# Short convolutions: the current-token tap taken straight from the projection's PSUM banks, with the buffer waits moved to match, and a later PE wait on the masked query-key product

A Trainium2 kernel in raw Bass, reviewed for correctness before it was run.

## The reference

~~~python
import jax, jax.numpy as jnp
from jax import lax
import numpy as np
D_MODEL = 1024
BATCH = 1
SEQ = 512
DEPTH = 1
N_META = 16
DN_HEADS = 8
DN_HEAD_DIM = 128
DN_WIDTH = DN_HEADS * DN_HEAD_DIM
DN_CONV = 4
CHUNK = 64
SC_WIDTH = D_MODEL
SC_CONV = 3
D_FF = -(-8 * D_MODEL // (3 * 256)) * 256
EPS = 1e-6
PROJ_WIDTHS = (DN_WIDTH, DN_WIDTH, DN_WIDTH, DN_WIDTH, DN_HEADS, DN_HEADS,
               SC_WIDTH, SC_WIDTH, SC_WIDTH, D_MODEL, D_MODEL)
IN_WIDTH = sum(PROJ_WIDTHS)
kernel_name = "hybrid_gdn_shortconv_meta_block"
def rms_norm(x, w):
    xf = x.astype(jnp.float32)
    y = xf * lax.rsqrt(jnp.mean(xf * xf, axis=-1, keepdims=True) + EPS)
    return (y * w.astype(jnp.float32)).astype(x.dtype)
def l2_normalize(x):
    xf = x.astype(jnp.float32)
    return xf * lax.rsqrt(jnp.sum(xf * xf, axis=-1, keepdims=True) + EPS)
def split_columns(t, widths):
    offs = np.cumsum(np.array(widths))[:-1].tolist()
    return jnp.split(t, offs, axis=-1)
def causal_depthwise_conv(x, w):
    k_len, ch = w.shape
    return lax.conv_general_dilated(
        x, w[:, None, :].astype(x.dtype), window_strides=(1,), padding=[(k_len - 1, 0)],
        dimension_numbers=('NWC', 'WIO', 'NWC'), feature_group_count=ch)
def chunk_gated_delta_rule(q, k, v, g, beta):
    bsz, seq_len, n_heads, dk = q.shape
    dv = v.shape[-1]
    pad = (-seq_len) % CHUNK
    n_chunks = (seq_len + pad) // CHUNK
    def front_pad(t):
        return jnp.pad(t, [(0, 0), (pad, 0)] + [(0, 0)] * (t.ndim - 2))
    def to_chunks(t):
        t = jnp.swapaxes(front_pad(t), 1, 2)
        return t.reshape(t.shape[:2] + (n_chunks, CHUNK) + t.shape[3:])
    q = to_chunks(q) * (dk ** -0.5)
    k = to_chunks(k)
    v = to_chunks(v)
    g = to_chunks(g)
    beta = to_chunks(beta)
    gc = jnp.cumsum(g, axis=-1)
    causal = jnp.tril(jnp.ones((CHUNK, CHUNK), dtype=bool))
    strict = jnp.tril(jnp.ones((CHUNK, CHUNK), dtype=bool), -1)
    decay = jnp.exp(jnp.where(causal, gc[..., :, None] - gc[..., None, :], -jnp.inf))
    k_beta = k * beta[..., None]
    v_beta = v * beta[..., None]
    a_mat = jnp.where(strict, jnp.einsum('bhncd,bhnsd->bhncs', k_beta, k) * decay, 0.0)
    eye = jnp.eye(CHUNK, dtype=a_mat.dtype)
    rhs = jnp.concatenate([v_beta, k_beta * jnp.exp(gc)[..., None]], axis=-1)
    sol = lax.linalg.triangular_solve(a_mat + eye, rhs, left_side=True, lower=True)
    u_val, w_cum = sol[..., :dv], sol[..., dv:]
    qk = jnp.einsum('bhncd,bhnsd->bhncs', q, k) * decay
    q_dec = q * jnp.exp(gc)[..., None]
    k_dec = k * jnp.exp(gc[..., -1:] - gc)[..., None]
    g_last = jnp.exp(gc[..., -1])
    def step(state, xs):
        q_i, k_i, u_i, w_i, qk_i, gl_i = xs
        v_new = u_i - jnp.einsum('bhcd,bhde->bhce', w_i, state)
        o_i = jnp.einsum('bhcd,bhde->bhce', q_i, state) + jnp.einsum('bhcs,bhse->bhce', qk_i, v_new)
        state = state * gl_i[..., None, None] + jnp.einsum('bhcd,bhce->bhde', k_i, v_new)
        return state, o_i
    xs = tuple(jnp.moveaxis(t, 2, 0) for t in (q_dec, k_dec, u_val, w_cum, qk, g_last))
    state0 = jnp.zeros((bsz, n_heads, dk, dv), dtype=jnp.float32)
    _, o = lax.scan(step, state0, xs)
    o = jnp.transpose(o, (1, 0, 3, 2, 4)).reshape(bsz, n_chunks * CHUNK, n_heads, dv)
    return o[:, pad:]
def hybrid_layer(h, norm1, w_in, conv_qkv, a_log, dt_bias, o_norm, w_dn_out, conv_sc,
                 w_sc_out, w_o, norm2, w_gate_up, w_down):
    bsz, seq_len, _ = h.shape
    xn = rms_norm(h, norm1)
    proj = xn @ w_in
    q, k, v, z, b_raw, a_raw, sc_c, sc_u, sc_b, gate_a, gate_b = split_columns(proj, PROJ_WIDTHS)
    qkv = jax.nn.silu(causal_depthwise_conv(jnp.concatenate([q, k, v], axis=-1), conv_qkv))
    q, k, v = jnp.split(qkv, 3, axis=-1)
    hd = (bsz, seq_len, DN_HEADS, DN_HEAD_DIM)
    q = l2_normalize(q.reshape(hd))
    k = l2_normalize(k.reshape(hd))
    v = v.reshape(hd).astype(jnp.float32)
    beta = jax.nn.sigmoid(b_raw.astype(jnp.float32))
    g = -jnp.exp(a_log.astype(jnp.float32)) * jax.nn.softplus(
        a_raw.astype(jnp.float32) + dt_bias.astype(jnp.float32))
    o = chunk_gated_delta_rule(q, k, v, g, beta)
    o = rms_norm(o, o_norm) * jax.nn.silu(z.reshape(hd).astype(jnp.float32))
    y_a = o.reshape(bsz, seq_len, DN_WIDTH).astype(h.dtype) @ w_dn_out
    y_b = (sc_b * causal_depthwise_conv(sc_c * sc_u, conv_sc)) @ w_sc_out
    mixed = jax.nn.sigmoid(gate_a) * y_a + jax.nn.sigmoid(gate_b) * y_b
    h = h + mixed @ w_o
    gt, up = jnp.split(rms_norm(h, norm2) @ w_gate_up, 2, axis=-1)
    return h + (jax.nn.silu(gt) * up) @ w_down
def setup_inputs(seed: int = 0) -> dict:
    key = jax.random.key(seed)
    ks = jax.random.split(key, 20)
    f32 = jnp.float32
    def nrm(k, shape, scale):
        return jax.random.normal(k, shape, f32) * scale
    def gain(k, shape):
        return 1.0 + 0.02 * jax.random.normal(k, shape, f32)
    dt = jnp.exp(jax.random.uniform(ks[5], (DEPTH, DN_HEADS), f32, np.log(1e-3), np.log(1e-1)))
    return {
        "x": nrm(ks[0], (BATCH, SEQ, D_MODEL), 1.0),
        "meta_tokens": nrm(ks[1], (N_META, D_MODEL), 1.0),
        "norm1": gain(ks[2], (DEPTH, D_MODEL)),
        "w_in": nrm(ks[3], (DEPTH, D_MODEL, IN_WIDTH), D_MODEL ** -0.5),
        "conv_qkv": nrm(ks[4], (DEPTH, DN_CONV, 3 * DN_WIDTH), DN_CONV ** -0.5),
        "a_log": jnp.log(jax.random.uniform(ks[6], (DEPTH, DN_HEADS), f32, 1.0, 16.0)),
        "dt_bias": dt + jnp.log(-jnp.expm1(-dt)),
        "o_norm": gain(ks[7], (DEPTH, DN_HEAD_DIM)),
        "w_dn_out": nrm(ks[8], (DEPTH, DN_WIDTH, D_MODEL), DN_WIDTH ** -0.5),
        "conv_sc": nrm(ks[9], (DEPTH, SC_CONV, SC_WIDTH), SC_CONV ** -0.5),
        "w_sc_out": nrm(ks[10], (DEPTH, SC_WIDTH, D_MODEL), SC_WIDTH ** -0.5),
        "w_o": nrm(ks[11], (DEPTH, D_MODEL, D_MODEL), D_MODEL ** -0.5),
        "norm2": gain(ks[12], (DEPTH, D_MODEL)),
        "w_gate_up": nrm(ks[13], (DEPTH, D_MODEL, 2 * D_FF), D_MODEL ** -0.5),
        "w_down": nrm(ks[14], (DEPTH, D_FF, D_MODEL), D_FF ** -0.5),
        "final_norm": gain(ks[15], (D_MODEL,)),
    }
def reference(x, meta_tokens, norm1, w_in, conv_qkv, a_log, dt_bias, o_norm, w_dn_out, conv_sc,
              w_sc_out, w_o, norm2, w_gate_up, w_down, final_norm):
    bsz = x.shape[0]
    meta = jnp.broadcast_to(meta_tokens[None].astype(x.dtype), (bsz, N_META, D_MODEL))
    h = jnp.concatenate([meta, x], axis=1)
    for layer in range(DEPTH):
        h = hybrid_layer(h, norm1[layer], w_in[layer], conv_qkv[layer], a_log[layer],
                         dt_bias[layer], o_norm[layer], w_dn_out[layer], conv_sc[layer],
                         w_sc_out[layer], w_o[layer], norm2[layer], w_gate_up[layer],
                         w_down[layer])
    return rms_norm(h, final_norm)[:, N_META:]
_drawn_inputs = setup_inputs
def setup_inputs(seed=0):
    import zlib
    import numpy as np
    out = dict(_drawn_inputs(seed))
    spreads = {}
    factors = {'norm1': 2.668, 'o_norm': 28.74, 'norm2': 13.072, 'final_norm': 8.188}
    for name, (base, spread) in spreads.items():
        noise = np.random.default_rng([zlib.crc32(name.encode()), seed]).standard_normal(out[name].shape)
        drawn = base * np.exp(spread * noise) if base else spread * noise
        out[name] = __import__('jax').numpy.asarray(drawn.astype(out[name].dtype))
    for name, factor in factors.items():
        out[name] = (out[name] * factor).astype(out[name].dtype)
    return out
~~~

## The kernel before

This version passed the check below.

Parts that the change does not touch are left out, as marked.

~~~python
from contextlib import ExitStack
import concourse.bass as bass
from concourse import mybir
D = 1024
T = 512
META = 16
L = META + T
HALF = L // 2
HEADS = 8
FF = 2816
KT = D // 128
FT = FF // 128
NJ = T // 128
EPS = 1e-6
LEVELS = [2, 4, 8, 16, 32, 64]
META_LEVELS = 3
WARM = 28
MASKED = LEVELS.index(32)
BLOCKS = [(kind, h) for h in range(HEADS) for kind in ("q", "k", "v", "z", "c", "u", "b")]
BLOCKS += [(kind, m) for m in range(KT) for kind in ("gb", "sc")]
BLOCKS += [("ga", 0)] + [x for m in range(KT - 1) for x in (("ga", m + 1), ("dn", m))] + [("dn", KT - 1)]
BLOCKS += [("wo", m) for m in range(KT)]
BLOCKS += [(kind, m) for m in range(FT) for kind in ("gate", "up")]
MAIN = len(BLOCKS)
DOWN = FT * KT // 8
STREAM = MAIN + DOWN
AT = {b: n for n, b in enumerate(BLOCKS)}
WIDE = ("q", "k", "v", "c", "u")
CONV = ("q", "k", "v", "u")
STEPS = 28
PRE = 20
DELTA_FROM = 4
NORM1, NORM2, NORMF = 0, 8, 16
CQKV = 24
CSC = CQKV + 24 * 4
ONORM = CSC + 8 * 3
ALOG = ONORM + 1
DTB = ALOG + 8
NSMALL = DTB + 8
CI, CTRI, CREV, CLEV = 0, 1, 2, 3
NCONST = CLEV + 1 + MASKED
EXP_LN_FROM = [AT["c", h] for h in range(HEADS)] + [AT["wo", 0], MAIN + 1]
GATES = [b for b in BLOCKS if b[0] in ("gb", "ga")]
DOWN_ENDS = {MAIN + (FT * m + FT - 1) // 8 + 1: m for m in range(KT)}
# ... lines 45 to 51 left out
def hybrid_block_kernel(nc, h_t, w_stream, w_ba, small, consts, out):
    f32 = mybir.dt.float32
    f32r = mybir.dt.float32r
    ALU = mybir.AluOpType
    ACT = mybir.ActivationFunctionType
    ctx = ExitStack()
    with ctx:
        def sem(name):
            return ctx.enter_context(nc.semaphore(name))
        def sb(name, shape, dt=f32, where=ctx):
            return where.enter_context(nc.sbuf_tensor(name, shape, dt))
        bank = [ctx.enter_context(nc.psum_tensor(f"bank{i}", [128, 512], f32)) for i in range(8)]
# ... lines 64 to 229 left out
        def wait_result_read(engine, kind, m):
            if kind in ("q", "k", "v"):
                engine.wait_ge(raw_ready, 3 * m + ("q", "k", "v").index(kind) + 1)
            elif kind in ("gb", "ga"):
                engine.wait_ge(ge_ready, gate_number(kind, m) + 1)
            else:
                engine.wait_ge({"z": zs_ready, "c": c_ready, "u": c_used, "b": yb_ready, "sc": mixb_ready, "dn": dn_gated,
                                "wo": h1_ready, "gate": tg_ready, "up": f_ready}[kind], m + 1)
        def wait_gate_used(engine, i):
# ... lines 239 to 242 left out
        def _(sp):
            for part in range(4):
                sp.dma_start(h_in[:, 2 * part:2 * part + 2, :], h_t[:, 2 * part:2 * part + 2, :]).then_inc(h_loaded[part], 16)
            sp.dma_start(sm[:, :], small[:, :]).then_inc(small_in, 16)
            for n in range(STREAM):
                if n == 2:
# ... lines 249 to 258 left out
        def _(pool):
            chain = [0]
            def link(ins):
                chain[0] += 1
                ins.then_inc(pool_chain, 1)
                pool.wait_ge(pool_chain, chain[0])
            def mult(to, a, b):
                return nc.gpsimd.tensor_tensor(to, a, b, ALU.mult)
            nc.gpsimd.memset(ones, 1.0).then_inc(ones_ready, 1)
# ... lines 268 to 271 left out
            nc.gpsimd.memset(alev[:, :, :, :].rearrange("p l j c -> p (l j c)"), 0.0).then_inc(zeroed, 1)
            def split_weights(n, half):
                at = slice(512 * half, 512 * half + 512)
                pool.wait_ge(whi_ready, 2 * n + half + 1)
                if n >= 2:
                    pool.wait_ge(block_done, n - 1)
# ... lines 278 to 281 left out
            for k in range(1, KT, 2):
                pool.wait_ge(xhi_ready, k + 1)
                nc.gpsimd.tensor_tensor(x_lo[:, k, :], xnf[k % 4], x_hi[:, k, :].bitcast(f32),
                                        ALU.subtract).then_inc(xlo_ready, 1)
            def level_mask(l):
                b = LEVELS[l]
# ... lines 288 to 328 left out
            def evacuate(n, kind, m):
# ... lines 330 to 332 left out
                if kind == "wo":
# ... lines 334 to 336 left out
                    else:
                        pool.wait_ge(sqa_ready, m)
                        nc.gpsimd.tensor_tensor(sqa[:, :], sqa[:, :], sqt[:, m % 2, :], ALU.add).then_inc(sqa_ready, 1)
                if kind == "up":
                    pool.wait_ge(fhi_ready, m + 1)
                    nc.gpsimd.tensor_tensor(f_lo[:, m, :], ff[:, :], f_hi[:, m, :].bitcast(f32), ALU.subtract).then_inc(flo_ready, 1)
            delta = delta_steps()
            for n in range(STREAM + 1):
# ... lines 345 to 357 left out
                else:
                    pool.wait_ge(sqf_ready, m)
                    nc.gpsimd.tensor_tensor(sqa[:, :], sqa[:, :], sqt[:, m % 2, :], ALU.add).then_inc(sqf_ready, 1)
        @block.scalar
        def _(act):
            chain = [0]
            def link(ins):
                chain[0] += 1
                ins.then_inc(act_chain, 1)
                act.wait_ge(act_chain, chain[0])
            def copy(to, x):
                return nc.scalar.activation(to, x, ACT.Copy)
            def inverse_root(to, sums, scale, eps_column):
                link(nc.scalar.activation(to, sums, ACT.Ln, scale=scale, bias=eps[:, eps_column:eps_column + 1]))
                return nc.scalar.activation(to, to, ACT.Exp, scale=-0.5)
            nc.scalar.preload_act_table_set("natural_log_exp_and_others")
            act.wait_ge(ones_ready, 1)
            copy(ones_r[:, :], ones).then_inc(ones_split, 1)
            nc.scalar.activation(zeros_r[:, :], ones, ACT.Copy, scale=0.0).then_inc(zeros_ready, 1)
            for k in range(KT):
                act.wait_ge(h_loaded[k // 2], 16)
                if k >= 4:
                    act.wait_ge(x_added, max(1, k - 4))
                nc.scalar.activation(xnf[k % 4], h_in[:, k, :], ACT.Square).then_inc(x_squared, 1)
            def split_weights(n, half):
                at = slice(512 * half, 512 * half + 512)
                act.wait_ge(w_in[n % 3], 16 * (n // 3 + 1))
# ... lines 385 to 405 left out
            def token_factors():
                act.wait_ge(ba_done, 1)
                ba = dbank[2][:, 0:16 * (NJ + 1)].rearrange("p (j c) -> p j c", c=16)
                nc.scalar.activation(beta[:, :, :], ba[:, :, 0:HEADS], ACT.Exp, scale=-1.0).then_inc(eb_ready, 1)
                act.wait_ge(small_in, 16)
                nc.scalar.activation(nea[:, :], sm[:, ALOG:ALOG + HEADS], ACT.Exp).then_inc(eb_ready, 1)
                act.wait_ge(az_ready, 1)
                link(nc.scalar.activation(ga2[:, :, :], ga1[:, :, :], ACT.Abs))
                link(nc.scalar.activation(ga2[:, :, :], ga2[:, :, :], ACT.Exp, scale=-1.0))
                nc.scalar.activation(ga2[:, :, :], ga2[:, :, :], ACT.Ln, bias=1.0).then_inc(ln_ready, 1)
            def token_decays():
# ... lines 417 to 422 left out
                nc.scalar.activation(ga1[:, 1:, :].bitcast(f32r), cums[:, 0:32].rearrange("p (j c) -> p j c", c=HEADS), ACT.Copy)
                nc.scalar.activation(gc[0:META, 0, :], cums[0:META, 96:104], ACT.Copy)
                nc.scalar.activation(erev[0:META, 0, :], cums[0:META, 104:112], ACT.Exp).then_inc(exps_ready, 1)
            def delta_steps():
                for h in range(-1, HEADS):
                    nxt = h + 1
                    for step in range(0 if h >= 0 else PRE, STEPS):
                        if step == 1:
                            act.wait_ge(k_turned, h + 1)
                            for to, factor, first in ((kbe, be, 0), (kdec, erev, 1)):
                                for j in range(NJ):
                                    ins = nc.scalar.activation(to[:, j, :], dbank[0][:, 128 * j:128 * (j + 1)], ACT.Copy,
                                                               scale=factor[:, first + j, h:h + 1])
                            ins.then_inc(kd_ready, 1)
                        if step == 4:
# ... lines 438 to 455 left out
                        if step == 15:
                            act.wait_ge(w_done, h + 1)
                            nc.scalar.activation(flat(nwt), dbank[0][:, :], ACT.Copy, scale=-1.0).then_inc(nwt_ready, 1)
                        if step == 21 and nxt < HEADS:
                            act.wait_ge(km_sums, nxt + 1)
# ... lines 461 to 471 left out
                        if nxt < HEADS:
                            if step == 20:
                                act.wait_ge(qkv_ready, 3 * nxt + 2)
                                nc.scalar.activation(sqm[:, :], qkv[:, 1, 0:META], ACT.Square).then_inc(km_squared, 1)
                                link(nc.scalar.activation(flat(xd), qkv[:, 0, META:L], ACT.Square))
                                copy(flat(qo_hi), flat(xd)).then_inc(q_squared, 1)
                            if step == 21:
                                act.wait_ge(qkv_ready, 3 * nxt + 2)
                                link(nc.scalar.activation(flat(am), qkv[:, 1, META:L], ACT.Square))
                                copy(flat(k_hi), flat(am)).then_inc(k_squared, 1)
# ... lines 482 to 484 left out
                            if step == 24:
                                act.wait_ge(k_sums, nxt + 1)
                                act.wait_ge(km_copied, nxt + 1)
                                inverse_root(sqm[:, :], sqm[:, :], 1.0, 0)
                                inverse_root(flat(am), dbank[2][:, :], 1.0, 0).then_inc(k_root, 1)
                            if step == 24:
                                act.wait_ge(mdif_ready, nxt + 1)
                                nc.scalar.activation(mx[:, :], mx[:, :], ACT.Exp, scale=-1.0).then_inc(mx_ready, 1)
                            if step == 25:
                                copy(cols4(tm[:, :, :], 1, 1), const_cols(ident, 1, 1)).then_inc(tm_set, 1)
                                act.wait_ge(dif_ready, nxt + 1)
                                xtn = flat(xt[:, nxt % 2, :, :])
                                nc.scalar.activation(xtn, xtn, ACT.Exp, scale=-1.0).then_inc(xd_ready, 1)
                                nc.scalar.activation(flat(eg), dbank[1][:, :], ACT.Exp).then_inc(egc_ready, 1)
                        if h >= 0:
                            if step == 27:
                                act.wait_ge(o_sums, h + 1)
                                inverse_root(flat(osq), dbank[2][:, :], 1.0, 1).then_inc(o_root, 1)
                                act.wait_ge(ogf_ready, h + 1)
                                copy(og_hi[:, h, :], flat(xd)).then_inc(oghi_ready, 1)
                        yield
            def evacuate(n, kind, m):
                p = big[n % 2]
                act.wait_ge(block_done, n + 1)
                if kind in ("q", "k", "v"):
                    c = conv_number(kind, m)
                    if c >= 2:
                        act.wait_ge(conv_ready, c - 1)
                    else:
                        act.wait_ge(zeroed, 1)
                    copy(raw[:, c % 2, 3:3 + HALF], p[0][:, 0:HALF])
                    copy(raw[:, c % 2, 3 + HALF:3 + L], p[1][:, 0:HALF]).then_inc(raw_ready, 1)
                if kind == "c":
                    if m:
                        act.wait_ge(yblo_ready, m)
                    copy(cbuf[:, 0:HALF], p[0][:, 0:HALF])
                    copy(cbuf[:, HALF:L], p[1][:, 0:HALF]).then_inc(c_ready, 1)
                if kind == "z":
                    if m >= 2:
                        act.wait_ge(oglo_ready, m - 1)
                    nc.scalar.activation(zs[:, m % 2, :], p[0][:, :], ACT.Silu).then_inc(zs_ready, 1)
                if kind in ("gb", "ga"):
                    i = gate_number(kind, m)
                    if i >= 2:
                        wait_gate_used(act, i - 2)
                    else:
                        act.wait_ge(qdec_ready, HEADS)
                    nc.scalar.activation(egate[:, i % 2, :], p[0][:, :], ACT.Sigmoid).then_inc(ge_ready, 1)
                if kind == "gate" and m == 0:
                    act.wait_ge(h_sums, 1)
                    inverse_root(rs2[:, :], dbank[0][:, :], 1.0 / D, 0).then_inc(rs2_ready, 1)
                yield
                if kind in ("b", "dn"):
                    i = m if kind == "b" else KT + m
                    act.wait_ge(yb_ready, i + 1)
                    copy(yb_hi[:, m, :], ybf).then_inc(ybhi_ready, 1)
                if kind == "wo":
                    act.wait_ge(h1_ready, m + 1)
                    nc.scalar.activation(og_hi[:, m, :], h1[:, m, :], ACT.Copy,
                                         scale=sm[:, NORM2 + m:NORM2 + m + 1]).then_inc(hnhi_ready, 1)
                    if m >= 2:
                        act.wait_ge(sqa_ready, m - 1)
# ... lines 547 to 555 left out
            def silu(kind, h):
                i = ("q", "k", "v").index(kind)
                c = conv_number(kind, h)
                act.wait_ge(conv_ready, c + 1)
                if h:
                    act.wait_ge(qdec_ready, h)
                    act.wait_ge(qk_done, h)
                nc.scalar.activation(qkv[:, i, :], cv[:, c % 2, :], ACT.Silu).then_inc(qkv_ready, 1)
            delta = delta_steps()
            for n in range(STREAM + 1):
                chores = evacuate(n - 1, *BLOCKS[n - 1]) if 1 <= n <= MAIN else iter(())
                for q in range(4):
# ... lines 568 to 574 left out
                    if n >= DELTA_FROM:
                        next(delta, None)
                    next(chores, None)
                    if q in (1, 2) and n + 1 < STREAM and not weights_first and not weights_at_once:
                        split_weights(n + 1, q - 1)
# ... lines 580 to 599 left out
        def _(dve):
            chain = [0]
            def link(ins):
                chain[0] += 1
                ins.then_inc(dve_chain, 1)
                dve.wait_ge(dve_chain, chain[0])
            def mult(to, a, b):
                return nc.vector.tensor_tensor(to, a, b, ALU.mult)
            for k in range(1, KT):
                dve.wait_ge(x_squared, k + 1)
                if k > 1:
                    dve.wait_ge(x_added, k - 1)
                nc.vector.tensor_tensor(sums1, xnf[0] if k == 1 else sums1, xnf[k % 4], ALU.add).then_inc(x_added, 1)
            dve.wait_ge(small_in, 16)
            link(nc.vector.tensor_scalar(on_scaled[:, :], sm[:, ONORM:ONORM + 1], float(128) ** 0.5, None, ALU.mult))
            dve.wait_ge(rs1_ready, 1)
            for k in range(KT + 2):
                if k < KT:
                    if k >= 4:
                        dve.wait_ge(xlo_ready if k % 2 else xlo_even, k // 2 - 1)
                    nc.vector.scalar_tensor_tensor(xnf[k % 4], h_in[:, k, :], sm[:, NORM1 + k:NORM1 + k + 1], rs1[:, :],
                                                   ALU.mult, ALU.mult).then_inc(xn_ready, 1)
                if k >= 2 and k % 2 == 0:
                    dve.wait_ge(xhi_ready, k - 1)
                    nc.vector.tensor_tensor(x_lo[:, k - 2, :], xnf[(k - 2) % 4], x_hi[:, k - 2, :].bitcast(f32),
                                            ALU.subtract).then_inc(xlo_even, 1)
            dve.wait_ge(wba_hi_ready, 1)
            nc.vector.tensor_tensor(wba_lo[:, :, :].rearrange("p k c -> p (k c)"), wba[:, :],
                                    wba_hi[:, :, :].rearrange("p k c -> p (k c)").bitcast(f32), ALU.subtract).then_inc(wba_ready, 1)
            def token_factors():
# ... lines 630 to 632 left out
                dtb = sm[:, DTB:DTB + HEADS].unsqueeze(1).broadcast_to([128, NJ + 1, HEADS])
                nc.vector.tensor_tensor(ga1[:, :, :], ba[:, :, HEADS:16], dtb, ALU.add).then_inc(az_ready, 1)
                dve.wait_ge(eb_ready, 2)
                link(nc.vector.tensor_scalar(beta[:, :, :], beta[:, :, :], 1.0, None, ALU.add))
# ... lines 637 to 648 left out
            def delta_steps():
# ... lines 650 to 652 left out
                for h in range(-1, HEADS):
                    nxt = h + 1
                    for step in range(0 if h >= 0 else PRE, STEPS):
# ... lines 656 to 674 left out
                        if step == 2:
                            dve.wait_ge(qk_done, h + 1)
                            dve.wait_ge(xt_ready, h + 1)
                            xth = flat(xt[:, h % 2, :, :])
                            mult(xth, dbank[3][:, :], xth).then_inc(qkt_ready, 1)
                        if 4 <= step <= 14 and step % 2 == 0:
                            l = (step - 4) // 2
# ... lines 682 to 708 left out
                        if 17 <= step <= 21 and step % 2 and h >= 0:
# ... lines 710 to 712 left out
                            nc.vector.scalar_tensor_tensor(state[:, :], state[:, :], etot[:, j, h:h + 1], mbank[:, 0:128],
                                                           ALU.mult, ALU.add).then_inc(state_ready, 1)
                        if step == 25 and h >= 0:
                            dve.wait_ge(o_squared, h + 1)
# ... lines 717 to 731 left out
                            if step == 24:
                                dve.wait_ge(q_root, nxt + 1)
                                nc.vector.scalar_tensor_tensor(qkv[:, 0, META:L], qkv[:, 0, META:L], float(128) ** -0.5, flat(xd),
                                                               ALU.mult, ALU.mult).then_inc(q_ready, 1)
                                dve.wait_ge(gc_spread, nxt + 1)
                                link(nc.vector.tensor_tensor(xtn, chunks(dbank[1]), per_chunk(gc, nxt, 1), ALU.subtract))
                                nc.vector.scalar_tensor_tensor(flat(xtn), flat(xtn), -1.0, flat(xtn), ALU.mult,
                                                               ALU.max).then_inc(dif_ready, 1)
                            if step == 25:
                                dve.wait_ge(k_root, nxt + 1)
                                mult(qkv[:, 1, 0:META], qkv[:, 1, 0:META], sqm[:, :])
                                mult(qkv[:, 1, META:L], qkv[:, 1, META:L], flat(am)).then_inc(k_ready, 1)
                                dve.wait_ge(xd_ready, nxt + 1)
                                dve.wait_ge(k_ready, nxt + 1)
                                mult(am[:, :, :], xtn, per_chunk(beta, nxt, 1)).then_inc(xb_ready, 1)
                                mult(xtn, xtn, all_chunks(tri)).then_inc(xt_ready, 1)
                            if step == 26:
                                dve.wait_ge(v_turned, nxt + 1)
                                mult(vb[:, :, :], chunks(dbank[0]), per_chunk(beta, nxt, 1)).then_inc(vb_ready, 1)
                        if step == 27 and h >= 0:
                            if nxt < HEADS:
                                dve.wait_ge(q_ready, nxt + 1)
                            dve.wait_ge(o_root, h + 1)
                            link(nc.vector.scalar_tensor_tensor(flat(xd), dbank[3][:, :], on_scaled[:, 0:1], flat(osq), ALU.mult,
                                                                ALU.mult))
                            dve.wait_ge(zs_ready, h + 1)
                            mult(flat(xd), flat(xd), zs[:, h % 2, :]).then_inc(ogf_ready, 1)
                        yield
            def convolve(c, first_column, taps):
                to, x = cv[:, c % 2, :], raw[:, c % 2, :]
                n = taps.shape[1]
                for j in range(n):
                    xj = x[:, first_column + j:first_column + j + L]
                    if j == 0:
                        ins = nc.vector.tensor_scalar(to, xj, taps[:, 0:1], None, ALU.mult)
                    else:
                        ins = nc.vector.scalar_tensor_tensor(to, xj, taps[:, j:j + 1], to, ALU.mult, ALU.add)
                    if j < n - 1:
                        link(ins)
                        yield
                ins.then_inc(conv_ready, 1)
            def evacuate(n, kind, m):
                p = big[n % 2]
                dve.wait_ge(block_done, n + 1)
                if kind in ("q", "k", "v"):
                    i = ("q", "k", "v").index(kind)
                    c = conv_number(kind, m)
                    dve.wait_ge(raw_ready, 3 * m + i + 1)
                    if c < 2:
                        dve.wait_ge(xlo_ready, KT // 2)
                        dve.wait_ge(xlo_even, KT // 2)
                    elif kind != "k":
                        dve.wait_ge(qkv_ready, 3 * m + (i > 0))
                    yield from convolve(c, 0, sm[:, CQKV + 4 * (8 * i + m):CQKV + 4 * (8 * i + m) + 4])
                if kind == "u":
                    c = conv_number(kind, m)
                    dve.wait_ge(c_ready, m + 1)
                    if m == 0:
                        dve.wait_ge(zeroed, 1)
                    mult(raw[:, c % 2, 3:3 + HALF], p[0][:, 0:HALF], cbuf[:, 0:HALF])
                    mult(raw[:, c % 2, 3 + HALF:3 + L], p[1][:, 0:HALF], cbuf[:, HALF:L]).then_inc(c_used, 1)
                    dve.wait_ge(c_used, m + 1)
                    yield
                    dve.wait_ge(qkv_ready, 3 * m + 2)
                    yield from convolve(c, 1, sm[:, CSC + 3 * m:CSC + 3 * m + 3])
                if kind == "b":
                    if m:
                        dve.wait_ge(yblo_ready, m)
                    dve.wait_ge(conv_ready, 4 * m + 4)
                    mult(ybf, p[0][:, :], cv[:, conv_number("u", m) % 2, META:L]).then_inc(yb_ready, 1)
                if kind == "sc":
                    i = gate_number("gb", m)
                    dve.wait_ge(ge_ready, i + 1)
                    mult(mixb[:, m, 0:T], p[0][:, :], egate[:, i % 2, :]).then_inc(mixb_ready, 1)
                if kind == "dn":
                    i = gate_number("ga", m)
                    dve.wait_ge(ge_ready, i + 1)
                    dve.wait_ge(yblo_ready, KT + m)
                    mult(ybf, p[0][:, :], egate[:, i % 2, :]).then_inc(dn_gated, 1)
                    dve.wait_ge(dn_gated, m + 1)
                    dve.wait_ge(mixb_ready, m + 1)
                    nc.vector.tensor_tensor(ybf, ybf, mixb[:, m, 0:T], ALU.add).then_inc(yb_ready, 1)
                    if m == KT - 1:
                        dve.wait_ge(ybhi_ready, 2 * KT)
                        nc.vector.tensor_tensor(yb_lo[:, m, :], ybf, yb_hi[:, m, :].bitcast(f32), ALU.subtract).then_inc(yblo_last, 1)
                if kind == "wo":
                    dve.wait_ge(h_again, 16)
                    nc.vector.tensor_tensor(h1[:, m, :], p[0][:, :], h1[:, m, :], ALU.add).then_inc(h1_ready, 1)
                    dve.wait_ge(hnhi_ready, m + 1)
                    nc.vector.scalar_tensor_tensor(og_lo[:, m, :], h1[:, m, :], sm[:, NORM2 + m:NORM2 + m + 1],
                                                   og_hi[:, m, :].bitcast(f32), ALU.mult, ALU.subtract).then_inc(hnlo_ready, 1)
                if kind == "gate":
                    if m == 0:
                        dve.wait_ge(rs2_ready, 1)
# ... lines 826 to 837 left out
            for n in range(STREAM + 1):
                chores = evacuate(n - 1, *BLOCKS[n - 1]) if 1 <= n <= MAIN else iter(())
                for q in range(4):
                    if n >= DELTA_FROM:
                        next(delta, None)
                    next(chores, None)
                next(chores, None)
                if n == 0:
                    dve.wait_ge(bat_done, 1)
                    for s in range(2):
                        ins = nc.vector.tensor_copy(bat[:, s * HALF:(s + 1) * HALF], dbank[s][0:16, 0:HALF])
                    ins.then_inc(bat_copied, 1)
                if n == 1:
# ... lines 851 to 853 left out
                if n in DOWN_ENDS:
# ... lines 855 to 857 left out
                    else:
                        dve.wait_ge(down_done, m + 1 - sum(FT * (i + 1) % 8 == 0 for i in range(m)))
                    nc.vector.tensor_tensor(h1[:, m, :], big[m % 2][0][:, :], h1[:, m, :], ALU.add).then_inc(h2_ready, 1)
            dve.wait_ge(rs2_ready, 2)
            for m in range(KT):
                nc.vector.scalar_tensor_tensor(h1[:, m, :], h1[:, m, :], sm[:, NORMF + m:NORMF + m + 1], rs2[:, :], ALU.mult,
                                               ALU.mult).then_inc(y_ready, 1)
        @block.tensor
        def _(pe):
            def mm(o, w, x, start=True, stop=True):
                return nc.tensor.matmul(o, w, x, start=start, stop=stop)
            def products(outs, n, tile, x_h, x_l, first, last):
                wh = w_hi[:, n % 2, tile * 128:(tile + 1) * 128]
                wl = w_lo[:, n % 2, tile * 128:(tile + 1) * 128]
                for w, xs, a in ((wh, x_h, 0), (wh, x_l, 1), (wl, x_h, 2)):
                    for o, x in zip(outs, xs):
                        ins = mm(o, w, x, start=first and a == 0, stop=last and a == 2)
                return ins
            pe.wait_ge(ones_split, 1)
# ... lines 877 to 879 left out
            for s in range(2):
                ins = mm(big[0][s][:, 0:HALF], ones, sums1[:, s * HALF:(s + 1) * HALF])
            ins.then_inc(x_sums, 1)
            for _ in range(WARM // 3):
# ... lines 884 to 892 left out
            def turn_token_projections():
                pe.wait_ge(const_in, 16)
                pe.wait_ge(bat_copied, 1)
                for j in range(NJ + 1):
                    at = slice(0, 128) if j == 0 else slice(META + 128 * (j - 1), META + 128 * j)
                    ins = nc.tensor.transpose(dbank[2][:, 16 * j:16 * j + 16], bat[:, at], ident[0:16, 0:16])
                ins.then_inc(ba_done, 1)
# ... lines 900 to 913 left out
            def delta_steps():
                turn = nc.tensor.transpose
                c128 = [slice(128 * j, 128 * (j + 1)) for j in range(NJ)]
                c64 = [slice(64 * j, 64 * (j + 1)) for j in range(NJ)]
                tiles32 = [(slice(32 * i, 32 * (i + 1)), slice(16 * i, 16 * (i + 1))) for i in range(4)]
                tok = [slice(META + 128 * j, META + 128 * (j + 1)) for j in range(NJ)]
                qh, kh, vh = qkv[:, 0, :], qkv[:, 1, :], qkv[:, 2, :]
                for h in range(-1, HEADS):
                    nxt = h + 1
                    for step in range(0 if h >= 0 else PRE, STEPS):
# ... lines 924 to 952 left out
                                pe.wait_ge(u_ready, h + 1)
                            else:
                                pe.wait_ge(u_updated, done)
                            if l < MASKED:
                                pe.wait_ge(alev_ready, MASKED * h + l + 1)
                            if l == META_LEVELS + 2:
                                pe.wait_ge(mv_ready, h + 1)
                            if l == 1:
                                pe.wait_ge(mu_ready, h + 1)
                            if 1 <= l <= META_LEVELS:
                                mm(dbank[1][0:META, 256:264], malev[:, l - 1, :], cols(mu[:, :], LEVELS[l - 1], 1))
                            for j in range(NJ):
                                if l < MASKED:
                                    for rows, at in tiles32:
                                        ins = mm(compact(dbank[1])[rows, j, at], alev[rows, l, j, rows],
                                                 cols(um[rows, j, rows], b, 1))
                                else:
                                    for first, second, at in level_blocks(b):
                                        ins = mm(compact(dbank[1])[first, j, at], am[second, j, first], um[second, j, second])
                            ins.then_inc(p_done, 1)
                        if 4 <= step <= 14 and step % 2 == 0:
                            l = (step - 4) // 2
                            b = LEVELS[l]
                            done = len(LEVELS) * h + l
                            pe.wait_ge(pb_ready, done + 1)
                            if l == 0:
                                pe.wait_ge(mt_ready, h + 1)
                                pe.wait_ge(kd_ready, h + 1)
                                mm(dbank[0][0:META, 0:META], mt[:, :], ident[0:META, 0:META]).then_inc(mt_turned, 1)
                                pe.wait_ge(mkv_ready, h + 1)
                                pe.wait_ge(qkt_ready, h + 1)
                            else:
                                pe.wait_ge(t_updated, (len(LEVELS) - 1) * h + l)
                            if l == META_LEVELS + 1:
                                mm(dbank[1][0:META, 256:384], mu[:, :], mvb[:, :]).then_inc(mv_done, 1)
                            if l == META_LEVELS + 2:
                                mm(dbank[2][:, 256:384], mkdec[:, :], mvnew)
                            if 1 <= l <= META_LEVELS:
                                mm(dbank[2][0:META, 256:264], mt[:, :], cols(mpb[:, l - 1, :], LEVELS[l - 1], 1))
                            if 1 <= l < META_LEVELS:
                                mm(dbank[3][0:META, 256:264], mpb[:, l - 1, :], cols(mt[:, :], LEVELS[l - 1], 0))
                            if l == 0:
                                clear(dbank[2])
                            for j in range(NJ):
                                if l < MASKED:
                                    for rows, at in tiles32:
                                        ins = mm(compact(dbank[2])[rows, j, at], tm[rows, j, rows],
                                                 cols(pb[rows, l, j, rows], b, 1))
                                else:
                                    for first, second, at in level_blocks(b):
                                        ins = mm(compact(dbank[2])[first, j, at], tm[first, j, first], pbx[first, j, second])
                                    if l < len(LEVELS) - 1:
                                        for first, second, at in level_blocks(b)[:1]:
                                            ins = mm(compact(dbank[3])[second, j, at], pbx[first, j, second],
                                                     tm[first, j, first])
                            ins.then_inc(du_done, 1)
                        if step == 15:
                            pe.wait_ge(u_updated, len(LEVELS) * (h + 1))
                            for j in range(NJ):
                                ins = mm(dbank[0][:, c128[j]], kbe[:, j, :], um[:, j, :])
                            ins.then_inc(w_done, 1)
                        if step == 22 and nxt < HEADS:
                            if h < 0:
                                pe.wait_ge(tokens_ready, 1)
                            pe.wait_ge(q_split, nxt + 1)
                            spread_sums(dbank[0], flat(qo_hi), flat(q_lo)).then_inc(q_sums, 1)
                        if 16 <= step <= 22 and step % 2 == 0 and h >= 0:
                            j = (step - 16) // 2
                            if j == 0:
                                pe.wait_ge(nwt_ready, h + 1)
# ... lines 1023 to 1062 left out
                        if step == 24 and nxt < HEADS:
                            pe.wait_ge(q_root, nxt + 1)
                            pe.wait_ge(qkv_ready, 3 * nxt + 3)
                            for j in range(NJ):
                                ins = turn(dbank[0][:, c128[j]], vh[:, tok[j]], ident)
                            ins.then_inc(v_turned, 1)
                        yield
            delta = delta_steps()
            for n, (kind, m) in enumerate(BLOCKS):
                x_h, x_l = {"sc": (yb_hi, yb_lo), "dn": (og_hi, og_lo), "wo": (yb_hi, yb_lo), "gate": (og_hi, og_lo),
                            "up": (og_hi, og_lo)}.get(kind, (x_hi, x_lo))
# ... lines 1074 to 1077 left out
                if kind in WIDE:
                    parts = [slice(0, HALF), slice(HALF, L)]
                    outs = [big[n % 2][s][:, 0:HALF] for s in range(2)]
                else:
                    off = META if x_h is x_hi else 0
                    parts = [slice(off, off + T)]
                    outs = [big[n % 2][0][:, :]]
                for k in range(KT):
                    if k % 4 == 0:
                        pe.wait_ge(wlo_ready, 2 * n + k // 4 + 1)
                    if n == 0:
                        pe.wait_ge(xlo_ready if k % 2 else xlo_even, k // 2 + 1)
                    if kind in ("sc", "wo") and m == 0:
                        if kind == "wo" and k == KT - 1:
# ... lines 1092 to 1133 left out
def kernel(x, meta_tokens, norm1, w_in, conv_qkv, a_log, dt_bias, o_norm, w_dn_out, conv_sc, w_sc_out, w_o, norm2,
# ... lines 1135 to 1171 left out
    args = [nc.dram_tensor(k, a.shape, mybir.dt.from_np(a.dtype), kind="ExternalInput").ap() for k, a in arrays.items()]
    out = nc.dram_tensor("out", (128, KT, T), mybir.dt.float32, kind="ExternalOutput").ap()
# ... lines 1174 to 1177 left out
~~~

## The change

The last tap of each causal convolution multiplies the unshifted projection, which is still in PSUM when a block is evacuated. For q, k and v the Scalar engine now writes that product into `cv` while it copies the projection into `raw`; for u the Vector engine forms it in one `scalar_tensor_tensor` with `cbuf`. `convolve` then adds only the remaining taps, which takes one pass per q, k or v block off the Vector engine. The guards on `cv` move to the new first writer, and the PE waits for `qkt_ready` only before the first write that needs `dbank[3]` free.

~~~diff
--- before.py
+++ after.py
@@ -511,8 +511,16 @@
                     if c >= 2:
                         act.wait_ge(conv_ready, c - 1)
                     else:
                         act.wait_ge(zeroed, 1)
+                        act.wait_ge(xlo_ready, KT // 2)
+                        act.wait_ge(xlo_even, KT // 2)
+                    if kind == "k" and m:
+                        act.wait_ge(yb_ready, m)
+                    last = CQKV + 4 * (8 * ("q", "k", "v").index(kind) + m) + 3
+                    for s in range(2):
+                        nc.scalar.activation(cv[:, c % 2, s * HALF:(s + 1) * HALF], p[s][:, 0:HALF], ACT.Copy,
+                                             scale=sm[:, last:last + 1])
                     copy(raw[:, c % 2, 3:3 + HALF], p[0][:, 0:HALF])
                     copy(raw[:, c % 2, 3 + HALF:3 + L], p[1][:, 0:HALF]).then_inc(raw_ready, 1)
                 if kind == "c":
                     if m:
@@ -758,15 +766,12 @@
                             mult(flat(xd), flat(xd), zs[:, h % 2, :]).then_inc(ogf_ready, 1)
                         yield
             def convolve(c, first_column, taps):
                 to, x = cv[:, c % 2, :], raw[:, c % 2, :]
-                n = taps.shape[1]
+                n = taps.shape[1] - 1
                 for j in range(n):
                     xj = x[:, first_column + j:first_column + j + L]
-                    if j == 0:
-                        ins = nc.vector.tensor_scalar(to, xj, taps[:, 0:1], None, ALU.mult)
-                    else:
-                        ins = nc.vector.scalar_tensor_tensor(to, xj, taps[:, j:j + 1], to, ALU.mult, ALU.add)
+                    ins = nc.vector.scalar_tensor_tensor(to, xj, taps[:, j:j + 1], to, ALU.mult, ALU.add)
                     if j < n - 1:
                         link(ins)
                         yield
                 ins.then_inc(conv_ready, 1)
@@ -776,24 +781,24 @@
                 if kind in ("q", "k", "v"):
                     i = ("q", "k", "v").index(kind)
                     c = conv_number(kind, m)
                     dve.wait_ge(raw_ready, 3 * m + i + 1)
-                    if c < 2:
-                        dve.wait_ge(xlo_ready, KT // 2)
-                        dve.wait_ge(xlo_even, KT // 2)
-                    elif kind != "k":
-                        dve.wait_ge(qkv_ready, 3 * m + (i > 0))
                     yield from convolve(c, 0, sm[:, CQKV + 4 * (8 * i + m):CQKV + 4 * (8 * i + m) + 4])
                 if kind == "u":
                     c = conv_number(kind, m)
                     dve.wait_ge(c_ready, m + 1)
                     if m == 0:
                         dve.wait_ge(zeroed, 1)
+                    dve.wait_ge(qkv_ready, 3 * m + 2)
+                    last = CSC + 3 * m + 2
+                    halves = (slice(0, HALF), slice(HALF, L))
+                    for s, half in enumerate(halves):
+                        nc.vector.scalar_tensor_tensor(cv[:, c % 2, half], p[s][:, 0:HALF], sm[:, last:last + 1],
+                                                       cbuf[:, half], ALU.mult, ALU.mult)
                     mult(raw[:, c % 2, 3:3 + HALF], p[0][:, 0:HALF], cbuf[:, 0:HALF])
                     mult(raw[:, c % 2, 3 + HALF:3 + L], p[1][:, 0:HALF], cbuf[:, HALF:L]).then_inc(c_used, 1)
                     dve.wait_ge(c_used, m + 1)
                     yield
-                    dve.wait_ge(qkv_ready, 3 * m + 2)
                     yield from convolve(c, 1, sm[:, CSC + 3 * m:CSC + 3 * m + 3])
                 if kind == "b":
                     if m:
                         dve.wait_ge(yblo_ready, m)
@@ -979,17 +984,18 @@
                                 pe.wait_ge(mt_ready, h + 1)
                                 pe.wait_ge(kd_ready, h + 1)
                                 mm(dbank[0][0:META, 0:META], mt[:, :], ident[0:META, 0:META]).then_inc(mt_turned, 1)
                                 pe.wait_ge(mkv_ready, h + 1)
-                                pe.wait_ge(qkt_ready, h + 1)
                             else:
                                 pe.wait_ge(t_updated, (len(LEVELS) - 1) * h + l)
                             if l == META_LEVELS + 1:
                                 mm(dbank[1][0:META, 256:384], mu[:, :], mvb[:, :]).then_inc(mv_done, 1)
                             if l == META_LEVELS + 2:
                                 mm(dbank[2][:, 256:384], mkdec[:, :], mvnew)
                             if 1 <= l <= META_LEVELS:
                                 mm(dbank[2][0:META, 256:264], mt[:, :], cols(mpb[:, l - 1, :], LEVELS[l - 1], 1))
+                            if l == 1:
+                                pe.wait_ge(qkt_ready, h + 1)
                             if 1 <= l < META_LEVELS:
                                 mm(dbank[3][0:META, 256:264], mpb[:, l - 1, :], cols(mt[:, :], LEVELS[l - 1], 0))
                             if l == 0:
                                 clear(dbank[2])
~~~

## The check

The check is the build for the chip, then a run in the instruction-level simulator with its race detector on. The run must end, and the outputs must be finite and agree with the reference within bounds. The ways it can end:

A. it passes
B. a data race: two accesses to the same memory (SBUF, PSUM or DRAM) that nothing orders, a PSUM bank conflict among them
C. a semaphore race: a wait that different increments can meet, or an increment or clear that is not ordered with a wait and can change what the wait sees
D. deadlock or hang: instructions wait on each other for ever, whether the build finds the cycle, the simulator stops, or the run times out
E. NaN or inf turns up in an output or on the way
F. wrong values: finite, but they differ from the reference by more than the check allows
G. a read of memory that was never written or still holds another tile's data, or an access out of bounds
H. the build refuses the kernel: no space, an operand or instruction that the hardware rules do not allow, or a check of the builder such as low-precision accumulation
I. the chip stops the program with an error

## The review, before the run

**`cv`, the buffer whose first writer changes engine.** With `CONV = ("q","k","v","u")` and two slots, q and v of a head use slot 0, and k and u use slot 1. This takes `conv_number` as 4m + index, which agrees with `conv_ready, 4 * m + 4` in the b block.

- q(m), c=4m: `act.wait_ge(conv_ready, c - 1)` waits for 4m-1, so the Vector engine has finished v(m-1). The remaining reader is `silu("v", m-1)`, on the Scalar engine itself. Its call site is hidden. However, PE step 24 waits for `qkv_ready, 3 * nxt + 3` at n=7m-2, and the Scalar engine's step 1 (`k_turned`) at n=7m-1 depends on PE passing that. The silu is therefore issued before q(m) is evacuated at n=7m+1.
- k(m), c=4m+1: u(m-1) is finished at `conv_ready` 4m. Its reader is the b block on the Vector engine, closed by `act.wait_ge(yb_ready, m)`. b(0..m-1) give exactly m increments, and dn adds to this semaphore only later.
- v(m), c=4m+2: `conv_ready` 4m+1 covers q's convolution. `silu("q", m)` must precede n=7m+3 in Scalar order. Step 20 at n=7m+4 makes the Scalar engine wait on its own q and k silus. With one silu per block at a fixed lag, q's falls before v's evacuation.
- u(m): `dve.wait_ge(qkv_ready, 3 * m + 2)` now stands before the first write of slot 1, as it must.

A same-engine read followed by a write without a wait is already accepted in the passing version: `mult(am[:, :, :], xtn, ...)` then `mult(xtn, xtn, ...)`.

**Start-up.** The old Vector waits on `xlo_ready` and `xlo_even` imply that `cv` shares storage with `xnf`. Both waits now precede the Scalar write for c<2. The counts are 4 and 4, equal to `KT // 2`. The new read of `sm` on the Scalar engine is ordered through `xlo_even`, which the Vector engine raises after `small_in`.

**Handover to the Vector engine.** `raw_ready` sits on the last of four Scalar instructions, so it covers both `cv` halves. It also keeps PE off `big` until all four PSUM reads finish. In u, `c_used` follows the two new instructions, covering their PSUM and `cbuf` reads and the later read of `cv`.

**Arithmetic.** raw column 3+t holds token t. The removed passes were j=3 with first column 0 and j=2 with first column 1, both the unshifted token. The new columns end in +3 and +2 and match. `n = taps.shape[1] - 1` leaves three and two taps, each pass linked to the next. The halves are 0:264 and 264:528, so all of `cv` is written before it is read. Only the order of the fp32 operations changes.

**Operand rules.** Copy with a per-partition scale from `sm` is already used for `NORM2`. The u product has one PSUM tensor and one SBUF tensor, within the limit of one PSUM tensor input on the Trainium skill's "PSUM — Partial Sum Buffer" page.

**Deadlock.** The Scalar engine already waits for the same `yb_ready` value when evacuating b(m-1), two iterations earlier. The u wait moves by one yield and needs a silu from at least one iteration back. Neither adds a cycle.

**`qkt_ready`.** The Vector engine reads `dbank[3]` at step 2. The visible l=0 code writes only `dbank[0]` and `dbank[2]`; step 5 writes `dbank[1]`. The first visible `dbank[3]` write is at l=1, after the moved wait. Later uses of `xt` on PE follow it too.

This is the place that deserves the least trust. At l=0 PE also reads `tm` and clears `dbank[2]`, and the old wait could have ordered these by accident. `u_ready`, `alev_ready`, `kd_ready`, `mt_ready` and `mkv_ready` still stand there. The mask chain should follow the Vector engine's work on this head, hence the previous `o_root`. The hidden lines keep this from being a proof.

Chances: A 82, B 9, C 1, D 2, E 1, F 3, G 1, H 1, I 0.
Forecast: A

## The result

The version failed with a data race.

~~~text
RaceCondition: Single-core race (core 0)
WRITE(cv) without proper synchronization with prior op READ(cv) which is Activation instruction #43, but this WRITE is only synchronized with Activation instructions through #38.
Prior Instruction I-1759 : ACT Activation wait:S[conv_ready]>=1 out=[dt.float32@qkv_set:[[1584, 128], [1, 528]]] in=[dt.float32@cv_set:[[1056, 128], [1, 528]], 0, 1, 0] func=ActivationFunctionType.Silu  update:S[qkv_ready]++1
Current Instruction I-1776 : ACT Activation wait:S[conv_ready]>=1 out=[dt.float32@cv_set:[[1056, 128], [1, 264]]] in=[dt.float32@bank0_set:[[512, 128], [1, 264]], 0, dt.float32@sm_set+91:[[161, 128], [1, 1]], 0] func=ActivationFunctionType.Copy 
~~~

## The repair

A later version passed the same check. Against the failing version:

~~~diff
--- before.py
+++ after.py
@@ -510,18 +510,22 @@
                     c = conv_number(kind, m)
                     if c >= 2:
                         act.wait_ge(conv_ready, c - 1)
                     else:
                         act.wait_ge(zeroed, 1)
                         act.wait_ge(xlo_ready, KT // 2)
                         act.wait_ge(xlo_even, KT // 2)
                     if kind == "k" and m:
                         act.wait_ge(yb_ready, m)
+                    if kind == "q" and m:
+                        act.wait_ge(qkv_ready, 3 * m)
+                    if kind == "v":
+                        act.wait_ge(qkv_ready, 3 * m + 1)
                     last = CQKV + 4 * (8 * ("q", "k", "v").index(kind) + m) + 3
                     for s in range(2):
                         nc.scalar.activation(cv[:, c % 2, s * HALF:(s + 1) * HALF], p[s][:, 0:HALF], ACT.Copy,
                                              scale=sm[:, last:last + 1])
                     copy(raw[:, c % 2, 3:3 + HALF], p[0][:, 0:HALF])
                     copy(raw[:, c % 2, 3 + HALF:3 + L], p[1][:, 0:HALF]).then_inc(raw_ready, 1)
                 if kind == "c":
                     if m:
                         act.wait_ge(yblo_ready, m)
~~~

## Why

**Which instructions collide.** The message can be decoded from the constants. The later instruction takes its scale from `sm_set+91`. In the new lines `last = CQKV + 4 * (8 * i + m) + 3`, where i stands for the index call, and `CQKV = 24`. So 4(8i + m) = 64 and 8i + m = 16, which gives i = 2 and m = 0. This is the first half of the new `cv` write for v of head 0. Its number is c = 2, so it goes to slot c % 2 = 0.

The earlier instruction reads all 528 columns of slot 0 and waits for `conv_ready` 1. It writes at the start of `qkv_set`. `silu` waits for `conv_ready` c + 1, so c = 0 and i = 0, which is `silu("q", 0)`.

**Why nothing orders them.** The writer's guard is `act.wait_ge(conv_ready, c - 1)`, which for c = 2 is `conv_ready` 1. The silu waits for that same value. Reaching 1 shows that the Vector engine has finished q's convolution. It also shows that the Scalar copies into `raw` before it are done, because the convolution waited for `raw_ready`. It says nothing about the silu, which starts only after that event. None of the writer's other waits, `block_done` included, reaches the silu either: the checker finds synchronization through Activation #38, and the read is #43.

Both instructions run on the Scalar engine and the silu is issued first. The checker does not count that issue order as completion of the read.

**What was lost.** Before the change the first writer of `cv` was the Vector engine, guarded by `dve.wait_ge(qkv_ready, 3 * m + (i > 0))`. For v of head 0 that is `qkv_ready` 1, the completion increment of exactly this silu. The change deleted that line when the first write moved to the Scalar engine. In its place v got only the `conv_ready` wait that had guarded `raw`.

**The repair.** For v it adds `act.wait_ge(qkv_ready, 3 * m + 1)`. For head 0 that is 1, so the write starts only after the silu's own increment. The old threshold is back, on the new writer. This is a cure and not a silencing, because the wait is on the completion of the reader.

For q with m > 0 it adds `act.wait_ge(qkv_ready, 3 * m)`, the other half of the deleted line. It covers `silu("v", m - 1)` on the same slot. It has no part in the reported pair, which lies in head 0. Whether q needs it is not settled. PE waits for `qkv_ready, 3 * nxt + 3` at step 24 and the Scalar engine waits for `k_turned` at step 1, which may already order it. The lines that raise `k_turned` are left out, and the v wait alone was not run.

**What has no part in it.** The repair leaves the following alone, and the later version passes with them:
- the `yb_ready` wait for k;
- the moved `xlo_ready` and `xlo_even` waits;
- the u path;
- the shorter `convolve`;
- the moved `qkt_ready` wait.

The evidence does not show by what rule the checker accepts some same-engine pairs, such as the two `mult` calls on `xtn` in the Vector code.

## On a chip

Not settled: nothing shown measures a Scalar-engine read followed by an overwrite from the same engine. The Trainium skill's "ScalarE: Activation LUTs" page says back-to-back ACTIVATEs overlap by about 93 ns, and its "VectorE: DVE Perf Modes" page measures stale data only for a same-engine read after a write. The silu is issued first, so real harm would need the later write to land before the earlier instruction has fetched its input, and no evidence shows that it can.

## The review in hindsight

The review looked at the right buffer, slot and pair and computed the right value: "`conv_ready` 4m+1 covers q's convolution". It went wrong in what it took from the next step: "With one silu per block at a fixed lag, q's falls before v's evacuation." That holds for the reported pair, but it establishes issue order on the Scalar engine, not completion of the read.

The gap was closed with "A same-engine read followed by a write without a wait is already accepted in the passing version". The example given is a pair of Vector instructions. That the checker would treat the pair on `cv` alike was assumed.

The diff itself held the warning. It deletes `dve.wait_ge(qkv_ready, 3 * m + (i > 0))`, and no wait on `qkv_ready` takes its place on the new writer for q or v. Setting m = 0 for v gives a writer and a reader that both wait for `conv_ready` 1, so neither wait can order the two.

For q the review looked for a chain of waits through PE. Asking for the same for v of head 0 would have found none.

## What to carry to other kernels

When the first write of a reused buffer moves to another engine, list the waits that the old writer held and find each one's counterpart on the new writer, with the numbers of the first trip put in. Two compute instructions, a reader and an overwriter, that wait for the same semaphore value are not ordered by it; to be ordered, the overwriter needs the reader's own completion increment, a wait that can be met only after it, or, on the same engine, an explicit drain between the two. Do not let issue order on one engine stand in for that wait, and do not carry one same-engine pair that passed over to another.
